# A change to a kernel

A Trainium2 kernel in Tile. Each change is traced through the code before it is run; then its result is given, and at the end why.

## The inputs

From the reference program:

~~~python
D_MODEL = 1024
BATCH = 1
SEQ = 512
DEPTH = 1
GRID_W = 64
D_MIX = 256
N_BRANCH = 4
EPS = 1e-6
HY_ORDER = 2
HY_SHORT = 3
HY_BANDS = 16
HY_EMB = 2 * HY_BANDS + 1
HY_FFN = 64
HY_TARGET = 1e-2
HY_FAST_DECAY = 0.3
HY_SLOW_DECAY = 1.5
FN_GROUPS = 4
MLA_HEADS = 4
MLA_NOPE = 64
MLA_ROPE = 32
MLA_V = 64
MLA_Q_RANK = 256
MLA_KV_RANK = 128
ROPE_THETA = 10000.0
Q_BLOCK = 128
NA_HEADS = 4
NA_HEAD_DIM = D_MIX // NA_HEADS
NA_WIN_R = 8
NA_WIN_C = 16
N_EXPERTS = 16
EC_CAPACITY_FACTOR = 2
D_FF_EXPERT = 1024
PLE_DIM = 256
HY_COLS = 3 * D_MIX
FN_COLS = D_MIX
NA_COLS = 3 * D_MIX
GATE_COLS = N_BRANCH * D_MODEL
IN_SIZES = (HY_COLS, FN_COLS, MLA_Q_RANK, MLA_KV_RANK, MLA_ROPE, NA_COLS, GATE_COLS)
IN_COLS = sum(IN_SIZES)
kernel_name = "hybrid_hyena_fnet_mla_natten_ec_moe_encoder"
~~~

The reference program's inputs, by name, type and shape:

~~~text
x: float32 [1, 512, 1024]
p: float32 [1, 1, 512, 256]
norm1_g: float32 [1, 1024]
w_in: float32 [1, 1024, 6304]
b_gate: float32 [1, 4096]
hy_conv_w: float32 [1, 3, 768]
hy_conv_b: float32 [1, 768]
hf_w1: float32 [1, 33, 64]
hf_b1: float32 [1, 64]
hf_freq: float32 [1, 2, 64]
hf_w2: float32 [1, 64, 64]
hf_b2: float32 [1, 64]
hf_w3: float32 [1, 64, 1024]
hy_skip: float32 [1, 2, 256]
q_norm_g: float32 [1, 256]
w_uq: float32 [1, 256, 384]
kv_norm_g: float32 [1, 128]
w_ukv: float32 [1, 128, 512]
rpb: float32 [1, 4, 15, 31]
w_br: float32 [1, 4, 256, 1024]
w_out: float32 [1, 1024, 1024]
norm2_g: float32 [1, 1024]
w_router: float32 [1, 1024, 16]
w_e_gate: float32 [1, 16, 1024, 1024]
w_e_up: float32 [1, 16, 1024, 1024]
w_e_down: float32 [1, 16, 1024, 1024]
norm3_g: float32 [1, 1024]
w_ple_gate: float32 [1, 1024, 1024]
w_ple_proj: float32 [1, 256, 1024]
final_g: float32 [1024]
~~~

## The kernel

This version passes the check below. Parts that the changes do not touch are left out, as marked.

~~~python
import math
from contextlib import ExitStack, contextmanager, nullcontext
import numpy as np
import concourse.bass as bass
from concourse import mybir
F32 = mybir.dt.float32
F32R = mybir.dt.float32r
I32 = mybir.dt.int32
U32 = mybir.dt.uint32
AF = mybir.ActivationFunctionType
ALU = mybir.AluOpType
AX = mybir.AxisListType
PSUM = bass.MemoryType.PSUM
DRAM = bass.MemoryType.DRAM
D = 1024
T = 512
R, C = 8, 64
EPS = 1e-6
NEG = -1.0e30
TWO_PI_1 = 6.28125
TWO_PI_2 = float(np.float32(2 * math.pi - 6.28125))
TWO_PI_3 = float(np.float32(2 * math.pi - 6.28125 - float(np.float32(2 * math.pi - 6.28125))))
MAGIC = 12582912.0
PI_CLAMP = 3.1415925
TP = np.arange(T)
NAT = (TP % R) * C + TP // R
PAR = np.array([r * C + 2 * c2 + par for par in range(2) for c2 in range(32) for r in range(8)])
BIG = 10
HEAP = 26
MB = 11
NP = 14
LP = 100
FN = (2, 4)
XW = (0, 3)
SQP = (0, 1, 2, 4, 6)
PW = (2, 3)
KS = 4
WARM = 3
SOLO = (14, 15)
NEARLY = 8
SM = {}
def _smalls_layout():
    off = 0
    for name, n in (("g1", 8), ("bg", 32), ("cw0", 6), ("cw1", 6), ("cw2", 6), ("cb", 6), ("sk", 4), ("qg", 2),
                    ("kg", 1), ("g3", 8), ("g2", 8), ("fr0", 1), ("fr1", 1), ("fb1", 1), ("fb2", 1)):
        SM[name] = (off, n)
        off += n
    return off
NSM = _smalls_layout()
def shape_constants():
# ... lines 51 to 74 left out
    c["c_rope"] = np.stack([np.tile(co, (4, 1)), np.tile(si, (4, 1))], axis=1)
# ... lines 76 to 88 left out
    masks = []
    for typ, c0, k0, nk in ((0, 0, 0, 24), (1, 16, 8, 32), (2, 48, 40, 24)):
        cq = c0 + cl
        cs = np.clip(cq - 8, 0, 48)
        ck = k0 + np.arange(nk)
        ok = (ck[None, :] >= cs[:, None]) & (ck[None, :] < cs[:, None] + 16)
        masks.append(np.repeat(np.where(ok, 0.0, NEG), 8, axis=1))
# ... lines 96 to 98 left out
    c["c_nat"] = np.tile(NAT[None, :], (128, 1))
    return {k: np.ascontiguousarray(v, dtype=np.float32) for k, v in c.items()}
def layouts(inp):
# ... lines 102 to 132 left out
    def put(name, v):
        off, n = SM[name]
        v = np.asarray(v).reshape(n, -1).T
        sm[:v.shape[0], off:off + n] = v
# ... lines 137 to 154 left out
    o["g2b"] = a["norm2_g"]
    o["gfb"] = a["final_g"][None]
    o["p"] = a["p"][0, 0]
    o["w_router"] = a["w_router"][0].reshape(8, 128, 16).transpose(1, 0, 2)
# ... lines 159 to 167 left out
def in_order(tc, nc, mark, engine):
    last, on = None, False
    for i in list(nc.cur_bb.bb.instructions):
        if on and i.engine == engine:
            if last is not None:
                tc.add_manual_dep(i, last.name, mybir.DependencyInfo(
                    mybir.DependencyClass.NoSync, mybir.DependencyReason.DATA), reason="in order")
            last = i
        on = on or i is mark
def body(tc, nc, A, out):
    with ExitStack() as ctx:
        _body(ctx, tc, nc, A, out)
def _body(ctx, tc, nc, A, out):
    act, dve, pool, pe, sp = nc.scalar, nc.vector, nc.gpsimd, nc.tensor, nc.sync
    p0 = ctx.enter_context(tc.tile_pool(name="p0", bufs=1))
    dram = ctx.enter_context(tc.tile_pool(name="dram", bufs=1, space=DRAM))
    psum = ctx.enter_context(tc.tile_pool(name="psum", bufs=1, space=PSUM))
    NBANK = {"mm": 2, "pj": 1, "y": 1, "b": 2, "t": 2}
    def ps(tag):
        return psum.tile([128, 512], F32, name=f"ps_{tag}", tag=tag, bufs=NBANK[tag])
    sm = p0.tile([128, NSM], F32, name="sm")
    act.dma_start(sm, A["sm"])
    ident = p0.tile([128, 128], F32, name="ident")
    ones = p0.tile([128, 1], F32, name="ones")
    dve.memset(ones, 1.0)
    rfil = p0.tile([128, 4], F32, name="rfil")
    tiny = ctx.enter_context(tc.tile_pool(name="tiny", bufs=1))
    rbs = p0.tile([128, 512], F32, name="rbs")
    def S(name, i=0):
        o, n = SM[name]
        return sm[:, o + i:o + i + 1]
    act.activation(rfil[:, 0:1], ones, AF.Sin, scale=ones)
    dve.memset(rbs, 0.0)
    warm = ps("y")
    for i in range(WARM):
        pe.matmul(warm, rbs[:, 0:128], rbs, start=True, stop=True)
    hbg = p0.tile([128, 32], F32, name="hbg")
    dve.tensor_scalar(hbg, sm[:, SM["bg"][0]:SM["bg"][0] + 32], 0.5, None, op0=ALU.mult)
    def small(n, tag, dt=F32, bufs=8):
        return tiny.tile([128, 16], dt, name=tag, tag=tag, bufs=bufs)[:, :n]
    def rows(ap, b):
        return bass.AP(tensor=ap.tensor, offset=ap.offset + b * 16 * D, ap=[[D, 16], [C * D, 8], [1, D]])
    def rstd(v, scale, out=None, tag="r"):
        n = v.shape[1]
        ve = small(n, tag + "v", bufs=2)
        dve.tensor_scalar(ve, v, scale, EPS, op0=ALU.mult, op1=ALU.add)
        i = small(n, tag + "i", I32, bufs=2)
        dve.tensor_scalar(i, ve.bitcast(I32), 1, None, op0=ALU.arith_shift_right)
# ... lines 216 to 230 left out
    def row_bcast(r, tag="b"):
        p = ps(tag)
        for b in range(4):
            pe.matmul(p[:, b * 128:(b + 1) * 128], r[:, b:b + 1].to_broadcast([128, 128]), ident,
                      start=True, stop=True)
        return p
    ring = ctx.enter_context(tc.tile_pool(name="ring", bufs=6))
    mpool = ctx.enter_context(tc.tile_pool(name="mp", bufs=1))
    def MT(name, dt=F32):
        return mpool.tile([128, 512], dt, name=name, tag="m", bufs=MB)
    def YT(name, dt=F32R):
        return mpool.tile([128, 512], dt, name=name, tag="y", bufs=8)
    ctxL = ctx.enter_context(ExitStack())
    ctxR = ctx.enter_context(ExitStack())
    hpool = ctxL.enter_context(tc.tile_pool(name="hT", bufs=1))
    wsp = ctxL.enter_context(tc.tile_pool(name="wsplit", bufs=2))
    gp = ctxL.enter_context(tc.tile_pool(name="gp", bufs=1))
    rb = ctxL.enter_context(tc.tile_pool(name="rb", bufs=4))
    ctxB = ctxR.enter_context(ExitStack())
    pin = ctxB.enter_context(tc.tile_pool(name="pin", bufs=8, side="right"))
    heap = ctxB.enter_context(tc.tile_pool(name="heap", bufs=HEAP, side="right"))
    def H(name, dt=F32):
        return heap.tile([128, 512], dt, name=name, tag="h")
    def PIN(name):
        return pin.tile([128, 512], F32, name=name, tag="p")
    def U_():
        return gp.tile([128, 528], F32, name="U", tag="U", bufs=2)
    wq = {}
    def wload(key, src):
        t = ring.tile([128, 1024], F32, name="w", tag="w")
        sp.dma_start(t, src)
        wq[key] = t
    def wsplit(key):
        raw = wq.pop(key)
        hi = wsp.tile([128, 1024], F32R, name="whi", tag="whi")
        act.copy(hi, raw)
        lo = wsp.tile([128, 1024], F32R, name="wlo", tag="wlo")
        (pool if key in PW else dve).tensor_sub(lo, raw, hi.bitcast(F32))
        return hi, lo
    def split(name, v, alloc=H, eng=dve):
        n, w = v.shape
        hi = (YT if name == "ht" else alloc)(name + "h", F32R)[0:n, 0:w]
        lo = (YT if name == "P" else MT if name == "M" else alloc)(name + "l", F32R)[0:n, 0:w]
        act.copy(hi, v)
        eng.tensor_sub(lo, v, hi.bitcast(F32))
        return hi, lo
    def mms(p, w, ws, m, ms, start, stop):
        mm3(p, w[0][:, ws], w[1][:, ws], m[0][:, ms], m[1][:, ms], start, stop)
# ... lines 279 to 284 left out
    hhi = [hpool.tile([128, 512], F32R, name=f"hhi{k}") for k in range(8)]
    hlo = [hpool.tile([128, 512], F32R, name=f"hlo{k}") for k in range(8)]
    xt_ = []
    for i in range(4):
        t = ring.tile([128, 1024], F32, name="w", tag="w")
# ... lines 290 to 294 left out
    for k in range(8):
        x = xt_[k // 2][:, (k % 2) * 512:(k % 2 + 1) * 512]
        act.activation(hhi[k], x, AF.Copy, scale=S("g1", k))
        dve.scalar_tensor_tensor(hlo[k], x, S("g1", k), hhi[k].bitcast(F32), op0=ALU.mult, op1=ALU.subtract)
        if k == 1:
# ... lines 300 to 302 left out
    for k in range(8):
        x = xt_[k // 2][:, (k % 2) * 512:(k % 2 + 1) * 512]
        s2 = H("sq")
        if k in SQP:
            pool.tensor_mul(s2, x, x)
        else:
            act.activation(s2, x, AF.Square)
# ... lines 310 to 317 left out
    for i in range(4):
        t = YT("win", F32)
        sp.dma_start(t, A["c_win"][:, i])
        win.append(t)
# ... lines 322 to 333 left out
    def sin_layer(p, fr, fb):
        a = H("sa")[0:64]
        dve.tensor_scalar(a, p, S(fb)[0:64], S(fr)[0:64], op0=ALU.add, op1=ALU.mult)
        k = H("sk")[0:64]
        dve.tensor_scalar(k, a, 1.0 / (2 * math.pi), MAGIC, op0=ALU.mult, op1=ALU.add)
        dve.tensor_scalar(k, k, MAGIC, None, op0=ALU.subtract)
        for c in (TWO_PI_1, TWO_PI_2, TWO_PI_3):
            dve.scalar_tensor_tensor(a, k, -c, a, op0=ALU.mult, op1=ALU.add)
        dve.tensor_scalar(a, a, PI_CLAMP, -PI_CLAMP, op0=ALU.min, op1=ALU.max)
        act.activation(a, a, AF.Sin)
        return a
    def mm3(p, whi, wlo, mhi, mlo, start, stop):
        pe.matmul(p, whi, mhi, start=start, stop=False)
        pe.matmul(p, whi, mlo, start=False, stop=False)
        pe.matmul(p, wlo, mhi, start=False, stop=stop)
    def proj(whi, wlo, tag="mm"):
        p = ps(tag)
        for k in range(8):
            s = slice(k * 128, (k + 1) * 128)
            mm3(p, whi[:, s], wlo[:, s], hhi[k], hlo[k], k == 0, k == 7)
        return p
    def proj_in(m, dst, view=None):
        p = proj(*(w01[m] if m < 2 else wsplit(m)), "pj" if m == 2 else "mm")
        if view is None:
            dve.tensor_mul(dst, p, rbs)
        else:
            dve.tensor_mul(view(dst), p.rearrange("p (c a r) -> p a c r", a=2, r=8),
                           rbs.rearrange("p (c a r) -> p a c r", a=2, r=8))
    UC = []
    for m in range(6):
        U = U_()
# ... lines 365 to 369 left out
        t1 = H("c1")
        act.activation(t1, U[:, 8:520], AF.Identity, bias=S("cb", m), scale=S("cw1", m))
        dve.scalar_tensor_tensor(t1, U[:, 0:512], S("cw0", m), t1, op0=ALU.mult, op1=ALU.add)
        uc = H("uc")
# ... lines 374 to 391 left out
    for i in range(4):
# ... lines 393 to 399 left out
        P_, M_, Q_ = H("P"), H("M"), H("Q")
        for o in range(2):
# ... lines 402 to 404 left out
            act.activation(fb[o], fb[o], AF.Square)
            pool.tensor_add(Q_[:, s], fb[o][:, 0:256], fb[o][:, 256:512])
        if i:
            pool.tensor_add(Q_, Q_, Qs)
        Qs = Q_
        Pt.append(split("P", P_, eng=dve))
# ... lines 411 to 414 left out
    KR, KI = [], []
    for fc in range(2):
        fs = slice(fc * 128, (fc + 1) * 128)
        fi = slice(256 + fc * 128, 256 + (fc + 1) * 128)
        for src, sl, dst in ((Pt, fs, KR), (Mt, fi, KI)):
            pr = []
            for par in (1, 0):
# ... lines 422 to 424 left out
                if par:
                    od = H("od")
                    act.copy(od, p)
            kk = [MT("K0"), MT("K1")]
            dve.tensor_add(kk[0], p, od)
            dve.tensor_sub(kk[1], p, od)
# ... lines 431 to 439 left out
    def long_conv(z, o):
# ... lines 441 to 483 left out
        for c in range(2):
# ... lines 485 to 493 left out
            t = H("cv")
            act.activation(t, p, AF.Identity, bias=0.0, scale=rfil[:, o * 2 + c:o * 2 + c + 1])
            dve.scalar_tensor_tensor(t, z[c], S("sk", o * 2 + c), t, op0=ALU.mult, op1=ALU.add)
            res.append(t)
        return res
    Y = {}
    @contextmanager
    def later(n):
        c = tc.cur_priority
        tc.cur_priority = c + n
        yield
        if n:
            tc.cur_priority = c
    def put_y(n, c, t):
        hi = YT("yh")
        act.copy(hi, t)
        lo = YT("yl")
        dve.tensor_sub(lo, t, hi.bitcast(F32))
        Y[n, c] = hi, lo
# ... lines 513 to 526 left out
    M = [MT(f"M{d}") for d in range(8)]
    first = [True] * 8
    def gates(n):
        wbr = []
        for d in range(8):
            wload(("g", n, d), A["w_in"][18 + n * 8 + d])
            t = rb.tile([128, 256], F32, name="wb", tag="wb")
            sp.dma_start(t, A["w_br"][n * 8 + d])
            wbr.append(t)
        for d in range(8):
            bh = rb.tile([128, 256], F32R, name="bh", tag="bh", bufs=2)
            act.copy(bh, wbr[d])
            bl = rb.tile([128, 256], F32R, name="bl", tag="bl", bufs=2)
            dve.tensor_sub(bl, wbr[d], bh.bitcast(F32))
            p = proj(*wsplit(("g", n, d)))
            g = gp.tile([128, 512], F32, name="sg", tag="sg", bufs=3)
            dve.tensor_mul(g, p, rbs)
            act.activation(g, g, AF.Tanh, bias=hbg[:, n * 8 + d:n * 8 + d + 1], scale=0.5)
            q = ps("pj")
            for c in range(2):
                s = slice(c * 128, (c + 1) * 128)
# ... lines 548 to 562 left out
    BM = {}
    for typ, (m0, nk, mt, mo) in enumerate(((64, 192, 0, 0), (0, 256, 0, 192), (0, 192, 1, 0))):
        for pair in range(2):
            t = H("BM")
            for hh in range(2):
                pool.tensor_add(t[:, hh * nk:(hh + 1) * nk], rpb[pair][:, hh * 256 + m0:hh * 256 + m0 + nk],
                                mk[mt][:, mo:mo + nk])
            BM[typ, pair] = t
# ... lines 571 to 591 left out
    KB = ((0, 24, 0), (8, 32, 1), (24, 32, 1), (40, 24, 2))
    PIECES = (((0, 64, 0, 0), (64, 192, 1, 0)), ((0, 128, 1, 0), (128, 256, 2, 0)),
              ((0, 128, 2, 0), (128, 256, 3, 0)), ((0, 128, 3, 0), (128, 192, 0, 64)))
    for pair in range(2):
        py = ps("y")
        for b in range(4):
            k0, nkc, typ = KB[b]
            nk = nkc * 8
            if b % 2 == 0:
# ... lines 601 to 710 left out
    V = [H("V0"), H("V1")]
# ... lines 712 to 718 left out
    for pair in range(2):
        PT = {}
        for hh in range(2):
# ... lines 722 to 724 left out
            for b in range(4):
# ... lines 726 to 732 left out
                sm_ = small(1, "msm", bufs=4)
                act.activation(t, p, AF.Exp, bias=nm, scale=sc, accum_out=sm_)
                ri = small(1, "mri", bufs=4)
                dve.reciprocal(ri, sm_)
# ... lines 737 to 800 left out
    xr = ctx.enter_context(tc.tile_pool(name="xr", bufs=1, side="right", reuse_waits="tile"))
    X = [xr.tile([128, D], F32, name=f"X{b}") for b in range(4)]
    nat = xr.tile([128, T], F32, name="nat")
    ia = xr.tile([128, 32], F32, name="ia")
    iap = xr.tile([128, 8], F32, name="iap")
    iai = xr.tile([128, 8], I32, name="iai")
    wr = xr.tile([128, 8, 16], F32, name="wr")
    wo = ctxR.enter_context(tc.tile_pool(name="wo", bufs=8, side="right", reuse_waits="tile"))
    def load_out(half):
        r_ = []
        for kp in range(4):
            wload("o", A["w_out"][half * 4 + kp])
            raw = wq.pop("o")
            for kk in range(2):
                r = raw[:, kk * 512:(kk + 1) * 512]
                hi = wo.tile([128, 512], F32R, name="woh", tag="woh")
                act.copy(hi, r)
                lo = wo.tile([128, 512], F32R, name="wol", tag="wol")
                dve.tensor_sub(lo, r, hi.bitcast(F32))
                r_.append((hi, lo))
        return r_
    gates(2)
    gates(1)
    for b in range(4):
        sp.dma_start(X[b], rows(A["x"], b))
    wout = [load_out(0)]
    ctxL.close()
    xl = ctx.enter_context(tc.tile_pool(name="xl", bufs=1, reuse_waits="tile"))
    def XH(name, dt=F32):
        return xl.tile([128, 512], dt, name=name, tag="x", bufs=8)
    xT = [[XH("xT"), XH("xT")] for b in range(4)]
    xe = xl.tile([128, D], F32, name="xe")
    grow = xl.tile([128, D], F32, name="grow")
    same = xl.tile([128, 64], F32, name="same")
    one = xl.tile([128, 128], F32, name="one")
    e6 = [xl.tile([128, 64], F32, name=f"e6{i}") for i in range(2)]
    WG = [xl.tile([128, D], F32, name=f"WG{k}") for k in range(8)]
    zp = ctx.enter_context(tc.tile_pool(name="zp", bufs=5, reuse_waits="tile"))
    h2d = dram.tile([T, D], F32, name="h2d")
    def ZT(name):
        return zp.tile([128, D], F32, name=name, tag="z")
    pT = ZT("pT")
    wpp = [ZT("wpp") for k in range(2)]
    def bcast_row(t, ap):
        act.dma_start(t, bass.AP(tensor=ap.tensor, offset=ap.offset, ap=[[0, 128], [1, D]]))
    MG = []
    for d in range(8):
        hi = YT(f"Mh{d}")
        act.activation(hi, M[d], AF.Copy, scale=0.5)
        lo = MT("Ml", F32R)
        dve.scalar_tensor_tensor(lo, M[d], 0.5, hi.bitcast(F32), op0=ALU.mult, op1=ALU.subtract)
        MG.append((hi, lo))
    wout.append(load_out(1))
    act.dma_start(wr, A["w_router"])
    act.dma_start(pT, A["pT"].rearrange("p k t -> p (k t)"))
    for k in range(2):
        act.dma_start(wpp[k], A["w_ple_proj"][k])
    for k in range(8):
        dve.tensor_scalar(wr[:, k, :], wr[:, k, :], S("g2", k), None, op0=ALU.mult)
    bcast_row(grow, A["g2b"])
    act.dma_start(nat, A["c_nat"])
    act.dma_start(one, A["c_rev"])
    lgw = [xl.tile([128, 64], F32, name=f"lgw{i}") for i in range(2)]
    for i in range(2):
        dve.memset(lgw[i], 0.0)
    ss = small(8, "ss", bufs=1)
    r2 = small(4, "r2", bufs=1)
    lgp = ps("y")
    aTp = ps("pj")
    def sumsq(t, acc, junk):
        act.activation(junk, t, AF.Square, accum_out=acc)
    for half in range(2):
        s = slice(half * 512, (half + 1) * 512)
        for b in range(4):
            p = ps("mm")
            t = slice(b * 128, (b + 1) * 128)
            for k in range(8):
                mh, ml = MG[k]
                wh, wl = wout[half][k]
                pe.matmul(p, mh[:, t], wh, start=k == 0, stop=False)
                pe.matmul(p, mh[:, t], wl, start=False, stop=False)
                pe.matmul(p, ml[:, t], wh, start=False, stop=k == 7)
            dve.tensor_add(X[b][:, s], X[b][:, s], p)
            p = ps("t")
            for k in range(4):
                pe.transpose(p[:, k * 128:(k + 1) * 128], X[b][:, half * 512 + k * 128:half * 512 + (k + 1) * 128],
                             ident)
            act.copy(xT[b][half], p)
            sumsq(X[b][:, s], ss[:, half * 4 + b:half * 4 + b + 1], xe[:, (b % 2) * 512:(b % 2 + 1) * 512])
            if half == 1:
                for k in range(8):
                    pe.matmul(lgp[:, b * 16:(b + 1) * 16], xT[b][k // 4][:, (k % 4) * 128:(k % 4 + 1) * 128],
                              wr[:, k, :], start=k == 0, stop=k == 7)
                l_ = lgp[:, b * 16:(b + 1) * 16]
                mx = small(1, "rmx", bufs=2)
                dve.reduce_max(mx, l_, axis=AX.X)
                sb = small(1, "sb", bufs=2)
                dve.tensor_add(sb, ss[:, b:b + 1], ss[:, 4 + b:5 + b])
                r = r2[:, b:b + 1]
                rstd(sb, 1.0 / D, out=r)
                dve.tensor_scalar(mx, mx, r, -1.0, op0=ALU.mult, op1=ALU.mult)
                lg = small(16, "lg", bufs=2)
                sm_ = small(1, "rsm", bufs=2)
                act.activation(lg, l_, AF.Exp, bias=mx, scale=r, accum_out=sm_)
                ri = small(1, "rri", bufs=2)
                dve.reciprocal(ri, sm_)
                lw = lgw[b % 2]
                for h in range(2):
                    last = dve.tensor_scalar(lw[:, h * 32:h * 32 + 16], lg, ri, None, op0=ALU.mult)
                pe.transpose(aTp[0:64, b * 128:(b + 1) * 128], lw, ident)
    ctxR.close()
    big = ctx.enter_context(tc.tile_pool(name="big", bufs=BIG, side="right", reuse_waits="tile"))
    aT = xe[0:64, 0:256]
    for h, copy in ((0, act.copy), (1, dve.tensor_copy)):
        hs = slice(h * 32, (h + 1) * 32)
        copy(aT[hs].rearrange("p (r c) -> p c r", r=4),
             aTp[hs].rearrange("p (c r) -> p c r", r=8)[:, :, 4 * h:4 * h + 4])
    vals = xe[0:64, 256:384]
    idx = xe[0:64, 384:448].bitcast(U32)
    aT = [aT, xe[0:64, 736:992]]
    for i in range(8):
        s = slice(8 * i, 8 * i + 8)
        v, w = aT[i % 2], aT[(i + 1) % 2]
        dve.max(vals[:, s], v)
        if i < 7:
            dve.match_replace(out=w, in_to_replace=vals[:, s], in_values=v, imm_value=-1.0)
        dve.max_index(idx[:, s], vals[:, s], v)
    idf = xe[0:64, 448:576]
    twice = [idx[r].rearrange("p (i k) -> p i k", i=1).to_broadcast([32, 2, 64]) for r in (slice(0, 32), slice(32, 64))]
    dve.tensor_copy(idf[0:32].rearrange("p (i k) -> p i k", i=2), twice[0])
    dve.tensor_scalar(idf[32:64].rearrange("p (i k) -> p i k", i=2), twice[1], 256.0, None, op0=ALU.add)
    dve.tensor_copy(vals[:, 64:128], vals[:, 0:64])
    p = ps("t")
    pe.transpose(p[:, 0:64], idf, ident[0:64, 0:64])
    pe.transpose(p[:, 64:128], vals, ident[0:64, 0:64])
    tk = xe[:, 576:704]
    act.copy(tk, p[:, 0:128])
    tv = tk.rearrange("p (a h e) -> p a h e", a=2, h=2)[:, :, :, 0:16]
    p = ps("t")
    pv = p[:, 0:32].rearrange("p (a e) -> p a e", a=2)
    merge = pe.matmul(pv, one, tv[:, :, 1, :], start=True, stop=True)
    m = xe[:, 704:720]
    dve.tensor_tensor(m, tv[:, 1, 0], pv[:, 1], op=ALU.is_ge)
    dve.tensor_tensor(ia[:, 16:32], tv[:, 1, 0], pv[:, 1], op=ALU.max)
    d = xe[:, 720:736]
    dve.tensor_sub(d, tv[:, 0, 0], pv[:, 0])
    dve.tensor_mul(d, d, m)
    for par in range(2):
        r = slice(par * 64, (par + 1) * 64)
        dve.tensor_add(iai[r], d[r].rearrange("p (a b) -> p a b", b=2)[:, :, par],
                       pv[r, 0].rearrange("p (a b) -> p a b", b=2)[:, :, par])
    dve.tensor_add(ia[:, 0:16], d, pv[:, 0])
    for par in range(2):
        r = slice(par * 64, (par + 1) * 64)
        cast = dve.tensor_copy(iap[r], ia[r, 0:16].rearrange("p (a b) -> p a b", b=2)[:, :, par])
    for b in range(4):
        h2 = ZT("h2")
        with tc.issue_after(last.ins) if b == 3 else nullcontext():
            dve.scalar_tensor_tensor(h2, X[b], r2[:, b:b + 1], grow, op0=ALU.mult, op1=ALU.mult)
        act.dma_start(rows(h2d[:], b), h2)
    dst = [small(1, f"dst{i}", bufs=1) for i in range(2)]
    dsti = [small(1, f"dsti{i}", I32, bufs=1) for i in range(2)]
    for i, e in enumerate(SOLO):
        dve.tensor_scalar(dst[i], ia[:, e:e + 1], 2.0, None, op0=ALU.mult)
        dve.tensor_scalar(dst[i][64:128], dst[i][64:128], 1.0, None, op0=ALU.add)
        dve.tensor_copy(dsti[i], dst[i])
    for k in range(8):
        sp.dma_start(WG[k], A["w_ple_gate"][k])
        act.activation(WG[k], WG[k], AF.Copy, scale=S("g3", k))
    def parts(hi, lo, v, eng=dve):
        act.copy(hi, v)
        eng.tensor_sub(lo, v, hi.bitcast(F32))
    def xparts(b):
        r_ = []
        for i in range(2):
            p = ps("t")
            for k in range(4):
                pe.transpose(p[:, k * 128:(k + 1) * 128], X[b][:, (4 * i + k) * 128:(4 * i + k + 1) * 128], ident)
            r_.append((MT("xTh", F32R), YT("xTl")))
            parts(*r_[i], p)
        return r_
    nsplit = 0
    def gsplit(k, h, eng=dve):
        nonlocal nsplit
        if nsplit < 2:
            gh_.append((MT if nsplit else XH)("gh", F32R))
            gl_.append((MT if nsplit else XH)("gl", F32R))
        hi, lo = gh_[nsplit % 2], gl_[nsplit % 2]
        nsplit += 1
        parts(hi, lo, WG[k][:, h * 512:(h + 1) * 512], eng)
        return hi, lo
    xps, Z = [], []
    def base(i):
        bp, h = divmod(i, 2)
        if h == 0:
            for j in range(2):
                xps.append(xparts(2 * bp + j))
                Z.append(ZT("Z"))
        p = [ps("b"), ps("b")]
        for k in range(8):
            gh, gl = gsplit(k, h, (dve, pool)[k % 2])
            for j in range(2):
                hi, lo = xps[2 * bp + j][k // 4]
                t = slice((k % 4) * 128, (k % 4 + 1) * 128)
                mm3(p[j], hi[:, t], lo[:, t], gh, gl, k == 0, k == 7)
        for j in range(2):
            act.copy(Z[2 * bp + j][:, h * 512:(h + 1) * 512], p[j])
    gh_, gl_ = [], []
    n_w = 0
    def wtile(src):
        nonlocal n_w
        n_w += 1
        if n_w % (BIG + 6) < 6:
            t = ring.tile([128, 1024], F32, name="w", tag="w")
        else:
            t = big.tile([128, 1024], F32, name="w2", tag="w2")
        sp.dma_start(t, src)
        return t
    ys = [MT("ys"), MT("ys")]
    sg = XH("sg")
    hd = XH("hd").rearrange("p (a b c) -> p a b c", a=4, b=2)
    def fetch(j):
        return pool.indirect_dma_start(out=xe, out_offset=None, in_=h2d[:],
                                       in_offset=bass.IndirectOffsetOnAxis(ap=iai[:, j:j + 1], axis=0))
    def turn(j):
        r_ = []
        for i in range(2):
            p = ps("t")
            for k in range(4):
                c = slice((4 * i + k) * 128, (4 * i + k + 1) * 128)
                pe.transpose(p[:, k * 128:(k + 1) * 128], xe[:, c], ident)
            t = XH("xt")
            act.copy(t, p)
            r_.append(t)
        return r_
    def halves(t):
        return [t[:, 0:512], t[:, 512:1024]]
    def early(k):
        if k < 2:
            return [XH("we"), XH("we")]
        if k < 4:
            return [YT("we", F32), YT("we", F32)]
        return [MT("we"), MT("we")]
    def up(e, xts):
        wg, wu, wd = [], [], []
        for k in range(8):
            s = slice(k * 128, (k + 1) * 128)
            wg.append(wtile(A["w_e_gate"][e, s, :]))
            wu.append(wtile(A["w_e_up"][e, s, :]))
        for k in range(8):
            if e == 0 and k < NEARLY:
                wd.append(early(k))
                for h in range(2):
                    sp.dma_start(wd[k][h], A["w_e_down"][e, k * 128:(k + 1) * 128, h * 512:(h + 1) * 512])
            else:
                wd.append(halves(wtile(A["w_e_down"][e, k * 128:(k + 1) * 128, :])))
        g, u = ps("mm"), ps("mm")
        for k in range(8):
            for t, w in ((g, wg), (u, wu)):
                for h in range(2):
                    pe.matmul(t[h * 64:(h + 1) * 64], xts[k // 4][:, (k % 4) * 128 + (e % 2) * 64:(k % 4) * 128 + (e % 2 + 1) * 64], w[k][:, h * 512:(h + 1) * 512],
                              start=k == 0, stop=k == 7)
        act.activation(sg, g, AF.Silu)
        dve.tensor_mul(sg, sg, u)
        return wd
    def paired(y, lt, w, k0=0, k1=8, order=range(8)):
        for n, k in list(enumerate(order))[k0:k1]:
            for h in range(2):
                pe.matmul(y[h * 64:(h + 1) * 64], lt[:, k % 4, k // 4, :], w[k][h],
                          start=n == 0, stop=n == 7)
    def hidden():
        p = ps("t")
        for k in range(4):
            pe.transpose(p[:, k * 128:(k + 1) * 128], sg[:, k * 128:(k + 1) * 128], ident)
        act.copy(hd.rearrange("p a b c -> p (a b c)"), p)
    def down(e, wd):
        y = ps("y")
        paired(y, hd, wd)
        if e >= NP:
            return y
        r = slice((e % 2) * 64, (e % 2 + 1) * 64)
        for h in range(2):
            hs = slice(h * 64, (h + 1) * 64)
            act.activation(ys[h][r], y[hs], AF.Copy, scale=ia[hs, 16 + e:17 + e])
    def scatter(s_, hi, lo, add):
        for b in range(4):
            for h in range(2):
                p = ps("b")
                t = s_[:, b * 128:(b + 1) * 128]
                pe.matmul(p, t, hi[h], start=True, stop=False)
                pe.matmul(p, t, lo[h], start=False, stop=True)
                s = slice(h * 512, (h + 1) * 512)
                dve.tensor_add(add[b][:, s], add[b][:, s], p)
    def spread(j):
        sel = MT("sel", F32R)
        dve.tensor_scalar(sel, nat, iap[:, j:j + 1], None, op0=ALU.is_equal)
        yh, yl = [[MT("yh", F32R) for h in range(2)] for i in range(2)]
        for h in range(2):
            parts(yh[h], yl[h], ys[h])
        scatter(sel, yh, yl, X)
    def half(t, q, h):
        if h:
            dve.tensor_scalar(t, q, 0.5, None, op0=ALU.mult)
        else:
            act.activation(t, q, AF.Copy, scale=0.5)
    def project(blocks):
        for b in blocks:
            for h in range(2):
                q = ps(("pj", "y")[h])
                for k in range(2):
                    pe.matmul(q, pT[:, k * 512 + b * 128:k * 512 + (b + 1) * 128],
                              wpp[k][:, h * 512:(h + 1) * 512], start=k == 0, stop=k == 1)
                half(pp[b][h], q, 0)
    def project_rows():
        pg = MT("pg")
        pool.indirect_dma_start(out=pg[:, 0:256], out_offset=None, in_=A["p"],
                                in_offset=bass.IndirectOffsetOnAxis(ap=iai[:, 7:8], axis=0))
        p = ps("t")
        for k in range(2):
            pe.transpose(p[:, k * 128:(k + 1) * 128], pg[:, k * 128:(k + 1) * 128], ident)
        act.copy(pg[:, 256:512], p[:, 0:256])
        for i in range(2):
            q = ps("b")
            for k in range(2):
                t = slice(256 + k * 128 + i * 64, 256 + k * 128 + (i + 1) * 64)
                for h in range(2):
                    pe.matmul(q[h * 64:(h + 1) * 64], pg[:, t], wpp[k][:, h * 512:(h + 1) * 512],
                              start=k == 0, stop=k == 1)
            half(ppg[i], q, i)
    def embed():
        for i in range(2):
            r = slice(i * 64, (i + 1) * 64)
            with tc.issue_after(cast.ins):
                for j in range(2):
                    dve.tensor_copy(one[r, j * 64:(j + 1) * 64], ident[r, r])
        p = ps("t")
        for i, e in enumerate(SOLO):
            v = p[:, i * 64:(i + 1) * 64]
            pe.matmul(v, ia[0:64, e:e + 1].to_broadcast([64, 128]), ident[0:64, 0:64], start=True, stop=True)
            dve.tensor_scalar(e6[i], v, iap[:, 6:7], None, op0=ALU.is_equal)
        dve.tensor_scalar(same, p[:, 64:128], ia[:, 14:15], None, op0=ALU.is_equal)
    def gather():
        s1, sT = MT("s1"), MT("sT", F32R)
        dve.tensor_scalar(s1, nat, iap[:, 7:8], None, op0=ALU.is_equal)
        p = ps("t")
        for b in range(4):
            pe.transpose(p[:, b * 128:(b + 1) * 128], s1[:, b * 128:(b + 1) * 128], ident)
        act.copy(sT, p)
        q = [ps("b"), ps("b")]
        for b in range(4):
            t = sT[:, b * 128:(b + 1) * 128]
            for h in range(2):
                hi, lo = MT("xh", F32R), MT("xl", F32R)
                parts(hi, lo, X[b][:, h * 512:(h + 1) * 512])
                pe.matmul(q[h], t, hi, start=b == 0, stop=False)
                pe.matmul(q[h], t, lo, start=False, stop=b == 3)
        for i in range(2):
            for h in range(2):
                (dve.tensor_copy if h else act.copy)(xg[i][h * 64:(h + 1) * 64], q[h][i * 64:(i + 1) * 64])
    def spread_rows(m, y, t):
        q = ps("b")
        for h in range(2):
            pe.matmul(q[h * 64:(h + 1) * 64], m[h], y[h], start=True, stop=True)
        dve.tensor_add(t, t, q)
    def row_rstd(v, tag, junk):
        a = small(2, tag + "a", bufs=2)
        q = ps("t")
        for i in range(2):
            s = slice(i * 256, (i + 1) * 256)
            sumsq(v[:, s], a[:, i:i + 1], junk[:, s])
            pe.matmul(q[:, 0:1], one, a[:, i:i + 1], start=i == 0, stop=i == 1)
        return rstd(q[:, 0:1], 1.0 / D, tag=tag)
    def finish_start(x_, xgT, junk):
        for i in range(2):
            p = ps("t")
            s = slice(i * 256, (i + 1) * 256)
            for k in range(2 * i, 2 * i + 2):
                pe.transpose(p[:, k * 128:(k + 1) * 128], x_[:, k * 128:(k + 1) * 128], ident)
            act.copy(xgT[:, s], p[:, s])
        r = row_rstd(x_, "u", junk)
        dve.tensor_scalar(r, r, 0.5, None, op0=ALU.mult)
        return r
    def finish_gate(c, xgT, k0, k1):
        paired(c, xgT.rearrange("p (a b c) -> p a b c", a=4, b=2), [halves(w) for w in WG], k0, k1,
               (0, 4, 1, 5, 2, 6, 3, 7))
    def finish_end(i, x_, c, r, zg, junk):
        for s in (slice(0, 256), slice(256, 512)):
            act.activation(zg[:, s], c[:, s], AF.Tanh, scale=r)
            dve.scalar_tensor_tensor(zg[:, s], zg[:, s], 1.0, ppg[i][:, s], op0=ALU.add, op1=ALU.mult)
            dve.tensor_add(x_[:, s], x_[:, s], zg[:, s])
        r = row_rstd(x_, "w", junk)
        dve.tensor_mul(x_, x_, fin)
        dve.tensor_scalar(x_, x_, r, None, op0=ALU.mult)
    pp = [[YT("PP", F32) for i in range(2)] for b in range(2)] + [halves(grow), halves(ZT("pp3"))]
    with later(LP):
        project((0, 2))
    with later(LP), tc.issue_after(merge.ins):
        project((1, 3))
    g = fetch(0)
    xts = turn(0)
    mark = nc.cur_bb.bb.instructions[-1]
    for e in range(NP):
        wd = up(e, xts)
        if e % 2 == 0 and e:
            spread(e // 2 - 1)
        if e == 1:
            ppg = [rbs, MT("ppg")]
            project_rows()
        if e == 10:
            with tc.issue_after(g.ins):
                embed()
        if e == 12:
            xg = [MT("xg") for i in range(2)]
            gather()
        hidden()
        if e % 2:
            nxt = turn(e // 2 + 1)
        else:
            g = fetch(e // 2 + 1)
        down(e, wd)
        if e % 2:
            xts = nxt
    wd = up(14, xts)
    spread(6)
    for i in range(2):
        spread_rows([e6[i], e6[i]], ys, xg[i])
    hidden()
    y = down(14, wd)
    for i in range(4):
        base(i)
    fin = YT("fin", F32)
    for h in range(2):
        hs = slice(h * 64, (h + 1) * 64)
        pool.dma_start(fin[hs], bass.AP(tensor=A["gfb"].tensor, offset=A["gfb"].offset + h * 512, ap=[[0, 64], [1, 512]]))
    gfb = [YT("gfb", F32) for h in range(2)]
    for h in range(2):
        pool.dma_start(gfb[h], bass.AP(tensor=A["gfb"].tensor, offset=A["gfb"].offset + h * 512, ap=[[0, 128], [1, 512]]))
    y14, xgT = xe[:, 0:512], xe[:, 512:1024]
    act.activation(y14, y, AF.Copy, scale=ia[:, 30:31])
    dve.tensor_add(xg[0], xg[0], y14)
    spread_rows([same[0:64], same[64:128]], [y14[0:64], y14[64:128]], xg[1])
    r14 = finish_start(xg[0], xgT, y14)
    c14 = ps("pj")
    wd = up(15, xts)
    finish_gate(c14, xgT, 0, KS)
    hidden()
    y = down(15, wd)
    finish_gate(c14, xgT, KS, 8)
    xgT2, zg2 = MT("xgT"), MT("zg")
    for i in range(2):
        s = slice(i * 256, (i + 1) * 256)
        last = dve.scalar_tensor_tensor(xg[1][:, s], y[:, s], ia[:, 31:32], xg[1][:, s], op0=ALU.mult, op1=ALU.add)
    r15 = finish_start(xg[1], xgT2, zg2)
    c15 = ps("mm")
    with tc.issue_after(last.ins):
        finish_end(0, xg[0], c14, r14, y14, xgT)
    finish_gate(c15, xgT2, 0, 8)
    finish_end(1, xg[1], c15, r15, zg2, xgT2)
    in_order(tc, nc, mark, pe.engine)
    s3 = small(8, "s3", bufs=1)
    for b in range(4):
        for h in range(2):
            s = slice(h * 512, (h + 1) * 512)
            sumsq(X[b][:, s], s3[:, b * 2 + h:b * 2 + h + 1], nat)
    s3b = small(4, "s3b", bufs=1)
    dve.reduce_sum(s3b, s3.rearrange("p (b h) -> p b h", h=2), axis=AX.X)
    r3 = small(4, "r3", bufs=1)
    dve.tensor_scalar(r3, rstd(s3b, 1.0 / D), 0.5, None, op0=ALU.mult)
    for b in range(4):
        s4 = small(2, "s4", bufs=2)
        for h in range(2):
            s = slice(h * 512, (h + 1) * 512)
            z = Z[b][:, s]
            act.activation(z, z, AF.Tanh, scale=r3[:, b:b + 1])
            dve.scalar_tensor_tensor(z, z, 1.0, pp[b][h], op0=ALU.add, op1=ALU.mult)
            dve.tensor_add(X[b][:, s], X[b][:, s], z)
            sumsq(X[b][:, s], s4[:, h:h + 1], nat)
        s4b = small(1, "s4b", bufs=2)
        dve.tensor_add(s4b, s4[:, 0:1], s4[:, 1:2])
        r4 = rstd(s4b, 1.0 / D)
        for h in range(2):
            s = slice(h * 512, (h + 1) * 512)
            dve.scalar_tensor_tensor(X[b][:, s], X[b][:, s], r4, gfb[h], op0=ALU.mult, op1=ALU.mult)
        sp.dma_start(rows(out, b), X[b])
    for i in range(2):
        pool.indirect_dma_start(out=out.rearrange("t (h d) -> (t h) d", h=2),
                                out_offset=bass.IndirectOffsetOnAxis(ap=dsti[i], axis=0), in_=xg[i], in_offset=None)
_OUT = "out_0_dram"
def kernel(**inputs):
    import concourse.bacc as _bacc
    import concourse.tile as _tile
    from concourse.bass_utils import run_bass_kernel_spmd as _run
    nc = _bacc.Bacc("TRN2", target_bir_lowering=False, num_devices=1)
    arrays, aps = {}, {}
    for name, v in layouts(inputs).items():
        key = f"in_{name}_dram"
        arrays[key] = v
        aps[name] = nc.dram_tensor(key, v.shape, mybir.dt.from_np(v.dtype), kind="ExternalInput").ap()
    out = nc.dram_tensor(_OUT, (T, D), F32, kind="ExternalOutput").ap()
    with _tile.TileContext(nc) as tc:
        body(tc, nc, aps, out)
    r = _run(nc, [arrays], core_ids=[0])
    return r.results[0][_OUT].reshape(1, T, D)
~~~

## The check

Each version is built for the chip and then run in the instruction-level simulator with its race detector on. The run must end, and the outputs must be finite and agree with the reference within bounds. A version can fail by a data race, a semaphore race, a deadlock, NaN or inf, wrong values, a read of memory that it has not written, or a refusal by the build. The simulator fills memory that was never written with NaN and refuses most reads of bytes that still belong to an earlier tile. Tile gives a tile its slot at its first write; tiles of one tag take their slots in the order in which the code first writes them, while other ready work may be reordered; a deadlock over slots is found when the kernel is built. The race detector takes semaphore waits and drains, with what follows from them, as order. Queue order serves between TensorE's matmuls and transposes, except in the row-tile case below; on another engine it does not order a compute instruction's write after an earlier compute instruction's read, whatever the distance. It also counts as data races, when nothing orders them, two engines on one PSUM bank and 32-partition quadrant, reads included; two matmuls from different row tiles of one tiling mode into one bank and quadrant; and two Pool instructions in which different Q7 cores both read or both write the same 16 partitions, the cores being counted from each operand's start partition. A wait on an engine's compute instruction covers its earlier compute instructions. Most reads of SBUF or PSUM bytes last written under another tensor's name are refused, padding included.

## Change 1, to the kernel above

~~~diff
--- before.py
+++ after.py
@@ -998,7 +998,7 @@
                 Z.append(ZT("Z"))
         p = [ps("b"), ps("b")]
         for k in range(8):
-            gh, gl = gsplit(k, h, (dve, pool)[k % 2])
+            gh, gl = gsplit(k, h)
             for j in range(2):
                 hi, lo = xps[2 * bp + j][k // 4]
                 t = slice((k % 4) * 128, (k % 4 + 1) * 128)
@@ -1041,7 +1041,7 @@
         if k < 4:
             return [YT("we", F32), YT("we", F32)]
         return [MT("we"), MT("we")]
-    def up(e, xts):
+    def load(e):
         wg, wu, wd = [], [], []
         for k in range(8):
             s = slice(k * 128, (k + 1) * 128)
@@ -1054,14 +1054,21 @@
                     sp.dma_start(wd[k][h], A["w_e_down"][e, k * 128:(k + 1) * 128, h * 512:(h + 1) * 512])
             else:
                 wd.append(halves(wtile(A["w_e_down"][e, k * 128:(k + 1) * 128, :])))
-        g, u = ps("mm"), ps("mm")
-        for k in range(8):
-            for t, w in ((g, wg), (u, wu)):
+        return wg, wu, wd
+    def up_part(e, xts, w2, acc, k0, k1):
+        for k in range(k0, k1):
+            x = xts[k // 4][:, (k % 4) * 128 + (e % 2) * 64:(k % 4) * 128 + (e % 2 + 1) * 64]
+            for t, w in zip(acc, w2):
                 for h in range(2):
-                    pe.matmul(t[h * 64:(h + 1) * 64], xts[k // 4][:, (k % 4) * 128 + (e % 2) * 64:(k % 4) * 128 + (e % 2 + 1) * 64], w[k][:, h * 512:(h + 1) * 512],
-                              start=k == 0, stop=k == 7)
-        act.activation(sg, g, AF.Silu)
-        dve.tensor_mul(sg, sg, u)
+                    pe.matmul(t[h * 64:(h + 1) * 64], x, w[k][:, h * 512:(h + 1) * 512], start=k == 0, stop=k == 7)
+    def gated(acc):
+        act.activation(sg, acc[0], AF.Silu)
+        dve.tensor_mul(sg, sg, acc[1])
+    def up(e, xts):
+        wg, wu, wd = load(e)
+        acc = ps("mm"), ps("mm")
+        up_part(e, xts, (wg, wu), acc, 0, 8)
+        gated(acc)
         return wd
     def paired(y, lt, w, k0=0, k1=8, order=range(8)):
         for n, k in list(enumerate(order))[k0:k1]:
@@ -1220,37 +1227,42 @@
         down(e, wd)
         if e % 2:
             xts = nxt
-    wd = up(14, xts)
+    wg, wu, wd = load(14)
+    acc = ps("mm"), ps("mm")
+    up_part(14, xts, (wg, wu), acc, 0, 2)
     spread(6)
     for i in range(2):
         spread_rows([e6[i], e6[i]], ys, xg[i])
+    up_part(14, xts, (wg, wu), acc, 2, 8)
+    gated(acc)
+    base(0)
     hidden()
     y = down(14, wd)
-    for i in range(4):
-        base(i)
-    fin = YT("fin", F32)
+    y14, xgT = xe[:, 0:512], xe[:, 512:1024]
+    act.activation(y14, y, AF.Copy, scale=ia[:, 30:31])
+    dve.tensor_add(xg[0], xg[0], y14)
+    fin = MT("fin")
     for h in range(2):
         hs = slice(h * 64, (h + 1) * 64)
         pool.dma_start(fin[hs], bass.AP(tensor=A["gfb"].tensor, offset=A["gfb"].offset + h * 512, ap=[[0, 64], [1, 512]]))
-    gfb = [YT("gfb", F32) for h in range(2)]
+    gfb = [XH("gfb") for h in range(2)]
     for h in range(2):
         pool.dma_start(gfb[h], bass.AP(tensor=A["gfb"].tensor, offset=A["gfb"].offset + h * 512, ap=[[0, 128], [1, 512]]))
-    y14, xgT = xe[:, 0:512], xe[:, 512:1024]
-    act.activation(y14, y, AF.Copy, scale=ia[:, 30:31])
-    dve.tensor_add(xg[0], xg[0], y14)
+    base(1)
     spread_rows([same[0:64], same[64:128]], [y14[0:64], y14[64:128]], xg[1])
     r14 = finish_start(xg[0], xgT, y14)
-    c14 = ps("pj")
     wd = up(15, xts)
-    finish_gate(c14, xgT, 0, KS)
+    base(2)
     hidden()
     y = down(15, wd)
-    finish_gate(c14, xgT, KS, 8)
-    xgT2, zg2 = MT("xgT"), MT("zg")
+    xgT2, zg2 = XH("xgT"), XH("zg")
     for i in range(2):
         s = slice(i * 256, (i + 1) * 256)
         last = dve.scalar_tensor_tensor(xg[1][:, s], y[:, s], ia[:, 31:32], xg[1][:, s], op0=ALU.mult, op1=ALU.add)
+    c14 = ps("pj")
+    finish_gate(c14, xgT, 0, 8)
     r15 = finish_start(xg[1], xgT2, zg2)
+    base(3)
     c15 = ps("mm")
     with tc.issue_after(last.ins):
         finish_end(0, xg[0], c14, r14, y14, xgT)
~~~

### Trace

1. The hunks, in order.
- `gsplit(k, h)` in `base`: every split subtraction moves from alternating DVE/Pool to DVE.
- `up` is cut into `load`, `up_part` and `gated`; tags `w`, `w2`, `mm` and tile `sg`.
- Expert 14: `load(14)`, k=0..1, then `spread(6)` and `spread_rows`, then k=2..7, `gated`, `base(0)`, `hidden`, `down`.
- `y14`/`xgT` (views of `xe`) and the add into `xg[0]` come earlier; `fin` goes from tag `y` to tag `m`, `gfb` from `y` to `x`.
- `base(1)`, `base(2)`, `base(3)` are spread around expert 15. `c14` (tag `pj`) is taken after `down(15)` and filled in one call. `xgT2`, `zg2` go from `m` to `x`.

2. Do the split functions keep the arithmetic? `zip(acc, w2)` pairs (g, wg) and (u, wu), as the loop did. For e=14, k=0 the slice is columns 0:64 of `xts[0]`; for e=15, k=7 it is 448:512 of `xts[1]`. `start=k == 0` fires in the call (0,2) and `stop=k == 7` in the call (2,8). `load` returns all three lists, `up` returns `wd`, and the outer code keeps `wd` for `down(14)`. Names resolve.

3. Does holding a half-summed `mm` pair across `spread(6)` hurt the sum? `scatter` and `spread_rows` write `ps("b")` only, so the `mm` banks are untouched. The Trainium skill's PSUM page says a start flag clears bits over the written bank and quadrants only; groups in other banks do not matter. The two `h` halves lie in partitions 0:64 and 64:128, different quadrants of one bank, so their two starts do not clear each other.

4. Tag `x`, 8 slots. The eight `xT` are finished by the router. The e=0 `we` tiles are finished by `down(0)`. At `base(0)`: `sg`, `hd`, two `xt` from `turn(7)` (written at e=13), plus `gh`, `gl` from `nsplit` 0, which makes 6. The two `gfb` make 8. Then `xgT2`, `zg2` would make 10. Is anything freed in time? The two `xt` are last read in `up(15)`, which PE order places before `finish_start(xg[1], xgT2, zg2)`. So 8 − 2 + 2 = 8, exactly full. No later line makes an `XH`, and no line before `up(15)` needs `xgT2`. No circle.

5. Tag `m`, 11 slots. During `spread(6)`: `ys` 2, `ppg` 1, `xg` 2, `sel` 1, `yh` 2, `yl` 2 = 10. After `spread_rows` with `e6`, `ys` has no further use, since `down` returns `y` early for `e >= NP`. `base(0)`: `ppg` 1, `xg` 2, four `xTh`, and `gh`, `gl` 2 = 9; `fin` makes 10. The first `xTh` may take the one slot free in `spread(6)`; the others await its matmuls, which precede in PE order. `base(2)` needs four new `xTh`: one slot is free and the old four end with `base(1)`, earlier in PE order. Peak 10, or 11 while turning over.

6. Tag `y`, 8 slots: `pp[0]` and `pp[1]` hold 4 to the end, and four `xTl` per pair make 8. `base(2)` takes its four after `base(1)` ends. `fin` and `gfb` would have collided here in their earlier position; the diff moves them to the other two tags. The move is consistent.

7. Tag `z`, 5 slots: `pp3` plus four `Z`. `pT` and `wpp` end in `project_rows` at e=1 and `h2` long before. `Z[0]`, `Z[1]` are written in `base(0)`, the others in `base(2)`. Fits.

8. PSUM tags in PE order, since `in_order` chains every TensorE instruction after `mark`. `base(0)` takes both `b` banks after `spread_rows` has been read by DVE, and `act.copy(Z...)` empties them. `hidden` uses `t`. `down(14)` takes `y`, read by `act.activation(y14, y, ...)`, which comes before `down(15)` in the code and waits on nothing later. `c14` takes `pj`, last used by `project`. `c15 = ps("mm")` needs one `mm` bank of expert 15, freed by `gated`. Each tag's previous holder is read by an instruction needing only earlier matmuls.

9. Weights: 16 slots, ring 6 and big 10. The call order is unchanged, 24 tiles for 14 and 24 for 15. The first loads of 15 reuse slots of 14, whose last reader is `down(14)`, before `up(15)`. The eight `wd` of 15 reuse slots freed during `up(15)`, ahead of `down(15)`. `base(2)` between them needs `WG`, loaded before the expert loop, and no ring tile.

10. Does `base(0)` see final X? It needs every `scatter` into X, and `spread(6)` is the last one, coded before `base(0)`. Experts 14 and 15 go only to `xg`, so taking the bases before `down(14)` or `down(15)` changes no value. Reused `gh`/`gl` tiles are rewritten by ACT and DVE after matmuls that read them; Tile tracks that hazard.

11. `xe` views: `turn(7)` transposes read `xe` at e=13, and `fetch` has no later call. `y14` is written by ACT, read by the add and by `spread_rows`, then overwritten as junk in `finish_start`; tile tracking orders these. `xgT` must now survive until the later `finish_gate(c14, xgT, 0, 8)`. The next writer is `finish_end(0, ..., xgT)`, as junk in its `row_rstd`, coded after the gate. Between them `finish_start(xg[1], xgT2, zg2)` uses other tiles. It survives.

12. Row tiles: `spread_rows([same[0:64], same[64:128]], ...)` uses K=64 rows at 0 and 64, into q[0:64] and q[64:128], different quadrants. Is the same bank then written by K=128 matmuls of `base(2)` without order? The bank changes owner only after `dve.tensor_add(t, t, q)`, which waits on both matmuls. Likewise `base(1)` is drained by ACT before it. Ordered.

13. `with tc.issue_after(last.ins)` around `finish_end(0)`: `last` is the DVE step reading `y` of expert 15, whose inputs never depend on `finish_end(0)`. PE order places `base(3)` before the `row_rstd` matmuls; `base(3)` has no `xparts` and waits on DVE splits that are independent of `finish_end`. No cycle. `r14` is kept across `r15`, in the same `u` sequence as before; part of `rstd` is left out, and no `small` is added or reordered there.

14. Operands: `fin`, `gfb`, `xgT2` and `zg2` are F32 [128,512], matching their uses. `fin` is filled in two halves and both `gfb` entirely, by Pool DMAs into SBUF, before the reads. The DVE subtraction reads two SBUF tensors starting at partition 0, so there is no quadrant mismatch. Pool now does less, and no Pool pair is added.

15. Weighing: no fault was found. The riskiest new access is the write of `xgT2`/`zg2` into a tag `x` already full with `gfb`. It is closed by `wd = up(15, xts)`, the last reader of the two `xt` tiles, standing before `finish_start(xg[1], xgT2, zg2)`. The remaining doubt is slot accounting at exactly 8 in tags `x` and `y`. The forecast is that the version builds, runs to the end and agrees with the reference.

Verdict before the run: it passes the check (chance of passing: 90 in 100).

### Result

The version passed the check. It also gave the right result on a Trainium2 chip.

## Why change 1 passed

A near version deadlocked:

~~~text
DeadlockException: Deadlock detected!
Tile zg_7387 (needed by I-7417, InstActivation from kernel.py::871) is waiting for a slot of tag 'm' of pool 'mp' (bufs=11); all of that tag's slots are held by fin_7065, gh_6980, gl_6981, ppg_4999, xTh_7262, xTh_7271, xTh_7281, xTh_7290, xgT_7386, xg_6580, xg_6581.
If the tiles on a line above must be live at the same time, raise bufs= for their tag or give some of them another tag.
  line 1312, in kernel: with _tile.TileContext(nc) as tc:
~~~

From that version to this one:

~~~diff
--- before.py
+++ after.py
@@ -1256,5 +1256,5 @@
     hidden()
     y = down(15, wd)
-    xgT2, zg2 = MT("xgT"), MT("zg")
+    xgT2, zg2 = XH("xgT"), XH("zg")
     for i in range(2):
         s = slice(i * 256, (i + 1) * 256)
~~~

Rule, from the message and the code: tag `m` has 11 slots, and once all are held, a tile gets one only when an earlier one is finished. Held in `m` late in expert 15 are `fin` (1), one `gh`/`gl` pair (2), `ppg` (1), four `xTh` from `base(2)` and two `xg`, which makes 10. With `xgT2, zg2 = MT("xgT"), MT("zg")` the demand is 12. The near version's message lists exactly those 10 plus `xgT`, with `zg` waiting.

Nothing can free up for `zg` first. `finish_start(xg[1], xgT2, zg2)` writes it as the `sumsq` junk, and its `row_rstd` matmul stands before `base(3)` in the PE chain made by `in_order`. The four `xTh` and the `gh`/`gl` pair are still needed by `base(3)`, and `fin` and `xg` by `finish_end`. That circle is the likely one; the message prints only the holders.

`xgT2, zg2 = XH("xgT"), XH("zg")` keeps `m` at 10. Tag `x` then holds `sg`, `hd`, the first `gh`/`gl` pair, two `gfb` and two `xt`, 8 in all; the two `xt` end with `wd = up(15, xts)`, ahead of `finish_start(xg[1], ...)`, so the pair takes their places.

The trace in hindsight. The forecast was right. Step 4 decided it, with step 5's count of 10 in `m`; the message's list of holders agrees with that count.

Step 7, "`pT` and `wpp` end in `project_rows`": `project_rows` reads `wpp`, but `pT` is last read in `project`.

Step 9, "The first loads of 15 reuse slots of 14, whose last reader is `down(14)`": with 16 slots and 24 tiles an expert, the first eight reuse the gate and up tiles of k=4..7, last read by `up_part(14, xts, (wg, wu), acc, 2, 8)`; only the next eight reuse expert 14's down weights. The conclusion holds.

The pass settles the doubt about 8 slots in `x` and `y`. Step 13 rested partly on the left-out lines of `rstd`.

To carry over. When work is moved between two halves of a computation that shares slot tags, count each tag's live tiles at the new point, and for every new tile name a slot that is free, or whose last use stands earlier in the enforced TensorE order or needs only matmuls that do.
